# A change to a kernel

A Trainium2 kernel in raw Bass. Each change is traced through the code before it is run; then its result is given, and at the end why.

## The inputs

From the reference program:

~~~python
D_MODEL = 1024
BATCH = 1
SEQ = 512
DEPTH = 2
N_EVEN = (DEPTH + 1) // 2
N_ODD = DEPTH // 2
NORM_EPS = 1e-6
SSD_HEAD_DIM = 64
SSD_HEADS = 16
SSD_GROUPS = 2
SSD_HEADS_PER_GROUP = SSD_HEADS // SSD_GROUPS
SSD_STATE = 128
SSD_CHUNK = 128
CONV_WIDTH = 4
D_SSM = SSD_HEADS * SSD_HEAD_DIM
CONV_DIM = D_SSM + 2 * SSD_GROUPS * SSD_STATE
GLA_HEADS = 4
GLA_KEY_DIM = D_MODEL // 2
GLA_VAL_DIM = D_MODEL
GLA_HEAD_K = GLA_KEY_DIM // GLA_HEADS
GLA_HEAD_V = GLA_VAL_DIM // GLA_HEADS
GLA_GATE_RANK = 16
GLA_GATE_NORM = 16.0
GLA_CHUNK = 64
IN_SIZES = (D_SSM, CONV_DIM, SSD_HEADS, GLA_KEY_DIM, GLA_KEY_DIM, GLA_VAL_DIM, GLA_VAL_DIM, GLA_GATE_RANK)
IN_COLS = sum(IN_SIZES)
MIX_WIDTH = D_SSM + GLA_VAL_DIM
MLA_HEADS = 16
MLA_NOPE = 64
MLA_ROPE = 32
MLA_V = 64
MLA_Q_RANK = 384
MLA_KV_RANK = 256
ROPE_THETA = 10000.0
ATTN_BLOCK = 128
FFN_HIDDEN = -(-(8 * D_MODEL) // (3 * 256)) * 256
DEPTH_2 = 1
HG_HEADS = 8
HG_DK = 128
HG_DV = 128
HG_CHUNK = 64
RET_HEADS = 4
def setup_inputs(seed=0):
    out = dict(first_inputs(seed))
    for name, value in second_inputs(seed + 1).items():
        if name != "x":
            out[name + "_2"] = value
    return out
def setup_inputs(seed=0):
    import zlib
    import numpy as np
    out = dict(_drawn_inputs(seed))
    spreads = {}
    factors = {'ssd_norm': 2.933,
     'gla_norm': 3.985,
     'mix_norm_odd': 5.926,
     'q_lora_norm': 8.0,
     'kv_lora_norm': 6.973,
     'q_nope_norm': 8.0,
     'q_rope_norm': 8.0,
     'k_nope_norm': 8.0,
     'k_rope_norm': 8.0,
     'norm_mix_w_2': 3.226,
     'hg_norm_w_2': 24.043,
     'norm_ffn_w_2': 27.424,
     'final_norm_w_2': 7.752}
    for name, (base, spread) in spreads.items():
        noise = np.random.default_rng([zlib.crc32(name.encode()), seed]).standard_normal(out[name].shape)
        drawn = base * np.exp(spread * noise) if base else spread * noise
        out[name] = jnp.asarray(drawn.astype(out[name].dtype))
    for name, factor in factors.items():
        out[name] = (out[name] * factor).astype(out[name].dtype)
    return out
~~~

## The kernel

This version passes the check below. Parts that the changes do not touch are left out, as marked.

~~~python
import math
from contextlib import ExitStack, nullcontext
import numpy as np
import concourse.bass as bass
from concourse import mybir
F32 = mybir.dt.float32
F32R = mybir.dt.float32r
I32 = mybir.dt.int32
U32 = mybir.dt.uint32
ALU = mybir.AluOpType
ACT = mybir.ActivationFunctionType
AX = mybir.AxisListType
P = 128
T = 512
# ... lines 15 to 26 left out
        self.sem = ctx.enter_context(nc.semaphore(name))
        self.base = 0
    def at(self, n):
        return self.base + n
# ... lines 31 to 41 left out
def const_table():
# ... lines 43 to 54 left out
    for name, top, low in (("q_sum_even", 1.5, 3.0), ("q_sum_odd", 3.0, 1.5)):
        out[name] = np.where(s[None, :] < 64, top, low).astype(f) * out["ones64"]
    keep = np.ones((P, T), f)
    keep[:, ::P] = 0.0
    out["keep"] = keep
# ... lines 60 to 64 left out
    out["mla_sin"] = np.tile(np.sin(ang), (8, 1)).astype(f)
    scale = f(96.0 ** -0.5)
    flat, cos, sin = np.full((64, T), scale, f), out["mla_cos"][0:32] * scale, out["mla_sin"][0:32] * scale
    sin = np.concatenate([-sin[0:16], sin[16:32]])
    out["q_trig_even"] = np.concatenate([flat, cos, sin]).astype(f)
    out["q_trig_odd"] = np.concatenate([cos, sin, flat]).astype(f)
# ... lines 71 to 73 left out
    out["ret_sin"] = np.sin(ang).astype(f)
# ... lines 75 to 101 left out
class Core:
    def __init__(self, nc, ctx, dram):
# ... lines 104 to 109 left out
        self.w_hi = self.sb(ctx, "w_hi", [P, PARTS], F32R)
        self.w_lo = self.sb(ctx, "w_lo", [P, PARTS], F32R)
# ... lines 112 to 119 left out
        self.ps = ctx.enter_context(nc.psum_tensor("ps", [P, 8, T], F32))
# ... lines 121 to 180 left out
        at, n = CONST_AT[name]
        return self.dram["consts"][:, at:at + n]
RS = 7
def start(c, block, x_dram, then, weight, sq):
    at = CONST_AT["ident"][0]
# ... lines 186 to 200 left out
    def _(pool):
        pool.sem_inc(c.lo_done.sem, 2)
        for s in range(2):
            piece = slice(s * SLOT, s * SLOT + D)
            pool.wait_ge(c.hi_done.sem, c.hi_done.at(s + 1))
            pool.tensor_tensor(c.w_lo[:, piece], c.ring[:, piece], c.w_hi[:, piece].bitcast(F32), ALU.subtract
# ... lines 207 to 319 left out
    at = slice(SLOT, SLOT + width)
# ... lines 321 to 323 left out
def low_second(c, pool, width):
    at = slice(SLOT, SLOT + width)
    pool.wait_ge(c.hi_done.sem, c.hi_done.at(2))
    pool.tensor_tensor(c.w_lo[:, at], c.ring[:, at], c.w_hi[:, at].bitcast(F32), ALU.subtract).then_inc(c.lo_done.sem, 1)
class Normal:
# ... lines 329 to 349 left out
    def gpsimd(self, pool):
        c = self.c
        if self.width:
            at = slice(SLOT, SLOT + self.width)
            pool.wait_ge(c.hi_done.sem, c.hi_done.at(2))
            pool.tensor_tensor(c.w_lo[:, at], c.ring[:, at], c.w_hi[:, at].bitcast(F32), ALU.subtract
# ... lines 356 to 396 left out
def start_pieces(c, block, then, more=None):
# ... lines 398 to 406 left out
    def _(pool):
        if then:
            pool.sem_inc(c.lo_done.sem, 2)
        for s, piece in enumerate(then):
            at = slice(s * SLOT, s * SLOT + piece.shape[1])
            pool.wait_ge(c.hi_done.sem, c.hi_done.at(s + 1))
            pool.tensor_tensor(c.w_lo[:, at], c.ring[:, at], c.w_hi[:, at].bitcast(F32), ALU.subtract
# ... lines 414 to 418 left out
        at = slice(s * SLOT, s * SLOT + piece.shape[1])
        arrived(act, (c.slot0_loaded, c.slot1_loaded), s, s)
        act.copy(c.w_hi[:, at], c.ring[:, at]).then_inc(c.hi_done.sem, 1)
def passes(pe, out, w_hi, w_lo, x_hi, x_lo, start, stop):
    pe.matmul(out, w_hi, x_hi, start=start, stop=False)
    pe.matmul(out, w_hi, x_lo, start=False, stop=False)
    return pe.matmul(out, w_lo, x_hi, start=False, stop=stop)
def low_last(c, pe, out, w_hi, w_lo, x_hi, x_lo, n, start, stop, low):
    for k in range(n):
        at = slice(k * P, (k + 1) * P)
# ... lines 429 to 431 left out
    for k in range(n):
        mm = pe.matmul(out, w_lo[:, k * P:(k + 1) * P], x_hi(k), start=False, stop=stop and k == n - 1)
# ... lines 434 to 443 left out
def linear_block(c, ctx, w, kt, nb, hi, lo, dst, add, src, then, beside, root_of, normal, more, extra=(), rest=0,
# ... lines 445 to 481 left out
    with opened(c, run) as block:
# ... lines 483 to 566 left out
        def _(pool):
# ... lines 568 to 575 left out
            def one(i, r, q, m, s):
                pool.wait_ge(c.hi_done.sem, c.hi_done.at(1) + m)
                pool.tensor_tensor(half(c.w_lo, s), raw(s), half(c.w_hi, s).bitcast(F32), ALU.subtract
# ... lines 579 to 596 left out
            def low_then(s):
                nw = then[s].shape[1]
                pool.wait_ge(c.hi_done.sem, c.hi_done.at(1 + s + total))
                pool.tensor_tensor(half(c.w_lo, s, nw), raw(s, nw), half(c.w_hi, s, nw).bitcast(F32), ALU.subtract
# ... lines 601 to 609 left out
        def _(pe):
            if head:
                pe.sem_inc(c.piece_free.sem, 2)
            def one(i, r, q, m, s, first=False, second=False):
# ... lines 614 to 622 left out
                if plain:
                    mm = low_last(c, pe, c.ps[:, bank0 + r, :], half(c.w_hi, s), half(c.w_lo, s), lambda k: hi(q * pt + k),
                                  lambda k: lo(q * pt + k), pt, q == 0, q == np_ - 1, c.lo_done.at(3) + m)
                for k in range(0 if plain else pt):
# ... lines 627 to 637 left out
                    mm = passes(pe, c.ps[:, bank0 + r, :], half(c.w_hi, s)[:, at], half(c.w_lo, s)[:, at],
# ... lines 639 to 717 left out
def linear_tokens(c, w, kt, nb, hi, lo, dst, beside=None, run=None, head=True):
# ... lines 719 to 737 left out
    with opened(c, run) as block:
# ... lines 739 to 757 left out
        def _(pool):
            if not loads:
                pool.sem_inc(c.lo_done.sem, 2)
            def one(i, r, q, m, s):
                at = slice(s * SLOT, s * SLOT + wd)
                pool.wait_ge(c.hi_done.sem, c.hi_done.at(1) + m)
                pool.tensor_tensor(c.w_lo[:, at], c.ring[:, s * SLOT:s * SLOT + wd], c.w_hi[:, at].bitcast(F32), ALU.subtract
# ... lines 765 to 767 left out
        def _(pe):
            if head:
                pe.sem_inc(c.piece_free.sem, 2)
            def one(i, r, q, m, s, first=False):
                pe.wait_ge(c.lo_done.sem, c.lo_done.at(3) + m)
                for t in range(NCH):
                    if q == 0 and not first:
                        pe.wait_ge(c.bank_free.sem, c.bank_free.at(1 + t) + i * NCH)
                    tt = slice(t * P, (t + 1) * P)
                    for k in range(2):
                        at = slice(s * SLOT + k * T, s * SLOT + (k + 1) * T)
                        mm = passes(pe, c.ps[:, 4 * (r ^ flip) + t, :], hi(2 * q + k)[:, tt], lo(2 * q + k)[:, tt],
                                    c.w_hi[:, at], c.w_lo[:, at], q == 0 and k == 0, q == np_ - 1 and k == 1)
# ... lines 781 to 810 left out
class Beside:
# ... lines 812 to 838 left out
    def low(self, pool, m):
        c = self.c
        pool.wait_ge(c.hi_done.sem, c.hi_done.at(1 + m))
        pool.tensor_tensor(self.slot(c.w_lo, m), self.slot(c.ring, m), self.slot(c.w_hi, m).bitcast(F32), ALU.subtract
# ... lines 843 to 848 left out
    def products(self, pe, parts):
        c = self.c
        for n in range(self.part, self.part + parts):
# ... lines 852 to 863 left out
            for j in (2 * (k - DT), 2 * (k - DT) + 1):
                mm = pe.matmul(out, self.slot(c.w_lo, m)[:, j * P:(j + 1) * P], self.hi(j), start=False, stop=j == DT - 1)
# ... lines 866 to 868 left out
    def keep(self, act, m):
        c = self.c
        act.wait_ge(c.piece_free.sem, c.piece_free.at(3 + m))
        act.copy(self.dst(m), c.ps[:, self.banks[m % 2], :]).then_inc(c.bank_free.sem, 1)
        if m + 2 < self.nb:
            self.high(act, m + 2)
# ... lines 875 to 928 left out
class StateSpace:
# ... lines 930 to 947 left out
    def rows(self, ctx):
# ... lines 949 to 953 left out
        self.keep = c.sb(ctx, "keep", [NH, T])
# ... lines 955 to 966 left out
    def sync(self, sp, m):
        c, d = self.c, self.c.dram
        if m == 0:
            sp.dma_start(self.keep[:], c.const("keep")[0:NH, :]).then_inc(self.keep_loaded.sem, 16)
# ... lines 971 to 1005 left out
    def vector(self, dve, i):
        c = self.c
        if i == 0:
# ... lines 1009 to 1019 left out
            dve.tensor_tensor_scan(self.acum[:], self.keep[:], self.a[:], 0.0, ALU.mult, ALU.add).then_inc(self.acum_made.sem, 1)
# ... lines 1021 to 1049 left out
def ssd(c, z, xbc, state, then):
# ... lines 1051 to 1054 left out
    with ExitStack() as ctx:
# ... lines 1056 to 1059 left out
        S = c.sb(ctx, "state", [P, NG, CARRY, T])
# ... lines 1061 to 1068 left out
        with nc.Block() as block:
# ... lines 1070 to 1163 left out
            def _(pool):
# ... lines 1165 to 1177 left out
                pool.tensor_tensor(c.w_lo[:, 0:D], c.ring[:, 0:D], c.w_hi[:, 0:D].bitcast(F32), ALU.subtract
# ... lines 1179 to 1259 left out
def forget_attention(c, q, k, F, v, out, roots, gate, masks, masks_loaded, fill):
# ... lines 1261 to 1263 left out
    with ExitStack() as ctx:
# ... lines 1265 to 1268 left out
        S = c.sb(ctx, "S", [P, 2, CARRY, P])
# ... lines 1270 to 1273 left out
        moved, grown, kept, base_kept = tally("moved"), tally("grown"), tally("kept"), tally("base_kept")
# ... lines 1275 to 1297 left out
        with nc.Block() as block:
# ... lines 1299 to 1302 left out
            def _(pe):
# ... lines 1304 to 1309 left out
                def scores(h, l):
# ... lines 1311 to 1315 left out
                    if l < MASKED:
                        n = level(h, l) - 1
                        if n >= 2:
                            pe.wait_ge(kept.sem, kept.at(n - 1))
# ... lines 1320 to 1391 left out
            def _(act):
# ... lines 1393 to 1415 left out
                fill.keep(act, 0)
                fill.keep(act, 1)
                fill.silu(act, 0)
                fill.keep(act, 2)
                fill.silu(act, 1)
                for a in range(0, H - 2, 2):
                    keep_turn(a)
                    keep_turn(a + 1)
                    fill.keep(act, 3 + a)
# ... lines 1425 to 1431 left out
                    if a < H - 4:
                        fill.keep(act, 4 + a)
# ... lines 1434 to 1448 left out
            def _(dve):
# ... lines 1450 to 1472 left out
                def keep(h, l):
                    n = level(h, l) - 1
                    dve.wait_ge(level_done.sem, level_done.at(n + 1))
                    if n < 4:
                        dve.wait_ge(zeroed.sem, zeroed.at(1))
                        dve.wait_ge(masks_loaded.sem, masks_loaded.at(16))
                    if l == 0 and h >= 4:
                        dve.wait_ge(summed.sem, summed.at(h - 3))
                    masked(h, l, n % 2).then_inc(kept.sem, 1)
# ... lines 1482 to 1501 left out
                for a in range(0, H, 2):
                    decay(a, 0)
                    decay(a + 1, 0)
                    for l in range(1, LV + 1):
                        for h in (a, a + 1):
                            if l <= MASKED:
                                keep(h, l - 1)
# ... lines 1509 to 1544 left out
    c.spend(H * MASKED, level_done, kept)
# ... lines 1546 to 1634 left out
def direct_attention(c, x, v, out, gate, then):
    nc = c.nc
    H, W = 4, 2 * P
    with ExitStack() as ctx:
        kendT = c.sb(ctx, "kendT", [P, 2, T])
        S = c.sb(ctx, "S", [P, 2, 3, W])
        sq = c.sb(ctx, "sq", [P, 2, T])
        tally = c.tally
        scored, kept, turned, turn_kept = tally("scored"), tally("kept"), tally("turned"), tally("turn_kept")
# ... lines 1644 to 1646 left out
        with nc.Block() as block:
# ... lines 1648 to 1653 left out
            def _(pe):
                def cut(t, j):
                    return t[:, j * P:(j + 1) * P]
                def scores(h):
                    if h >= 2:
                        pe.wait_ge(kept.sem, kept.at(2 * (h - 1)))
# ... lines 1660 to 1681 left out
                def outputs(h):
                    pe.wait_ge(kept.sem, kept.at(2 * h + 2))
# ... lines 1684 to 1750 left out
            def _(dve):
                def keep(h):
                    dve.wait_ge(scored.sem, scored.at(h + 1))
                    if h >= 2:
                        dve.wait_ge(summed.sem, summed.at(h - 1))
                    chunks = lambda t, rows: t[rows, h % 2, :].rearrange("p (j t) -> p j t", t=P)
                    up, down = slice(0, 64), slice(64, P)
                    dve.copy_predicated(chunks(x.A, up), x.later[up, :].unsqueeze(1).broadcast_to([64, NCH, P]),
                                        chunks(c.ps, up)).then_inc(kept.sem, 1)
                    dve.copy_predicated(chunks(x.A, down)[:, :, 64:P],
                                        x.later[down, 64:P].unsqueeze(1).broadcast_to([64, NCH, 64]),
                                        chunks(c.ps, down)[:, :, 64:P]).then_inc(kept.sem, 1)
# ... lines 1763 to 1775 left out
                keep(0)
                for h in range(H):
                    if h + 1 < H:
                        keep(h + 1)
# ... lines 1780 to 1782 left out
            def _(pool):
                pool.sem_inc(c.lo_done.sem, 2)
                pool.wait_ge(c.hi_done.sem, c.hi_done.at(1))
                pool.tensor_tensor(c.w_lo[:, 0:D], c.ring[:, 0:D], c.w_hi[:, 0:D].bitcast(F32), ALU.subtract
# ... lines 1787 to 1793 left out
    c.spend(2 * H, kept, o_free, o_squared, gated)
    c.spend(CARRY * H, s_summed, s_made)
    c.started = (2, 1)
class GatedGates:
    def __init__(self, c, ctx, small, B):
        self.c, self.small, self.B = c, small, B
        self.keep = c.sb(ctx, "keep", [P, T])
# ... lines 1801 to 1807 left out
        self.loads = [(self.w2[32:48, :], c.dram["gla_gk_w2"], self.w2_loaded),
                      (self.keep[:], c.const("keep"), self.keep_loaded)]
# ... lines 1810 to 1832 left out
    def vector(self, dve, i):
        c, low = self.c, self.low
        if 4 <= i < 8:
# ... lines 1836 to 1846 left out
            dve.tensor_tensor_scan(self.B[:, k, :], self.keep[:], low[:, k, :], 0.0, ALU.mult, ALU.add
# ... lines 1848 to 1934 left out
def swiglu(c, layer, then, x_in, run, weight, ahead):
# ... lines 1936 to 1941 left out
    with ExitStack() as ctx:
        hid_hi = c.sb(ctx, f"hid_hi{layer}", [P, HT, T], F32R)
        hid_lo = c.sb(ctx, f"hid_lo{layer}", [P, HT, T], F32R)
        with ExitStack() as inner:
# ... lines 1946 to 1948 left out
            with nullcontext(run) as block:
# ... lines 1950 to 1990 left out
                def _(pool):
                    def low(p, m):
                            u, at = m % 2, slice((2 * (m % 2) + m // 2) * D, (2 * (m % 2) + m // 2 + 1) * D)
                            pool.wait_ge(c.hi_done.sem, c.hi_done.at(1 + m) + p * 4)
                            pool.tensor_tensor(c.w_lo[:, at], c.ring[:, u * SLOT:u * SLOT + D], c.w_hi[:, at].bitcast(F32),
# ... lines 1996 to 2006 left out
                    pool.tensor_tensor(c.w_lo[:, 0:DW], c.ring[:, 0:DW], c.w_hi[:, 0:DW].bitcast(F32), ALU.subtract
                                       ).then_inc(c.lo_done.sem, 1)
                @block.tensor
                def _(pe):
                    def tile(m, k):
                        w0 = (2 * (m % 2) + m // 2) * D
                        at = slice(w0 + k * P, w0 + (k + 1) * P)
                        return passes(pe, c.ps[:, (m + 2) % 4, :], c.w_hi[:, at], c.w_lo[:, at], hh(k), hl(k), k == 0, k == DT - 1)
                    def piece(p, m):
# ... lines 2016 to 2018 left out
                        mm = low_last(c, pe, c.ps[:, (m + 2) % 4, :], c.w_hi[:, w0], c.w_lo[:, w0], hh, hl, DT, True, True,
# ... lines 2020 to 2078 left out
def latent_attention(c, then, q, oq, x_in, run):
# ... lines 2080 to 2087 left out
    with ExitStack() as ctx:
        tally = c.tally
        mats_loaded, trig_loaded = tally("mats_loaded"), tally("trig_loaded")
        made, kept, tiles_read = tally("made"), tally("kept"), tally("tiles_read")
        lat_squared, lat_summed, lat_log, lat_rs = (
            tally("lat_squared"), tally("lat_summed"), tally("lat_log"), tally("lat_rs"))
        lat_normed, lat_high, lat_split = tally("lat_normed"), tally("lat_high"), tally("lat_split")
        rope_swapped, rope_turned, rope_made, rope_copied = (
            tally("rope_swapped"), tally("rope_turned"), tally("rope_made"), tally("rope_copied"))
        k_squared, k_summed, k_log, k_rs, k_normed = (
            tally("k_squared"), tally("k_summed"), tally("k_log"), tally("k_rs"), tally("k_normed"))
        q_squared, q_summed, q_log, q_rs, q_normed = (
            tally("q_squared"), tally("q_summed"), tally("q_log"), tally("q_rs"), tally("q_normed"))
        scored, masked, max_made, exp_done = tally("scored"), tally("masked"), tally("max_made"), tally("exp_done")
        turned, turn_kept, weighed = tally("turned"), tally("turn_kept"), tally("weighed")
        inverted, o_kept, o_turned, o_high, o_low = (
            tally("inverted"), tally("o_kept"), tally("o_turned"), tally("o_high"), tally("o_low"))
        key = c.sb(ctx, "k_heads", [P, HEADS, T])
        v = c.sb(ctx, "v", [P, NCH, D])
        trigs = c.sb(ctx, "q_trig", [P, 2, T])
        spare = c.sb(ctx, "spare", [P, T])
        mats = c.sb(ctx, "mats", [P, len(MATS), P])
        nm = c.sb(ctx, "neg_max", [P, 4])
        sm = c.sb(ctx, "row_sum", [P, 8])
        mat = {name: mats[:, m, :] for m, name in enumerate(MATS)}
        lat = v[:].rearrange("p j (a t) -> p (j a) t", t=T)
        kv_hi, kv_lo = c.h_hi[:, 3:5, :], c.h_lo[:, 3:5, :]
        cos, sin, rot = lat[:, 6, :], lat[:, 7, :], q[:, 7, :]
        tail = c.ring[:, PARTS - T:PARTS]
        q_sq = [lat[:, k, :] for k in (0, 1, 3, 4, 5, 7)] + [tail, spare[:]]
        probs = [c.ring[:, at:at + T] for at in (2 * T, 3 * T, SLOT + 2 * T)]
        turns = [tail, spare[:]]
        heads_out = [trigs[:, s, :].rearrange("p (i n) -> p i n", i=NCH) for s in range(2)]
        def kept_at(x):
# ... lines 2122 to 2127 stand in the diff
                at = CONST_AT[MATS[0]][0]
                sp.wait_ge(c.bank_free.sem, c.bank_free.at(2))
                sp.wait_ge(c.squares_added.sem, c.squares_added.at(DT - 1))
                sp.dma_start(mats[:].rearrange("p m n -> p (m n)"), d["consts"][:, at:at + len(MATS) * P]
                             ).then_inc(mats_loaded.sem, 16)
                for p in range(2, np_):
                    if p == 4:
                        for dst, name in ((cos, "mla_cos"), (sin, "mla_sin"), (trigs[:, 0, :], TRIG[0]), (trigs[:, 1, :], TRIG[1])):
                            sp.dma_start(dst, c.const(name)).then_inc(trig_loaded.sem, 16)
                    s = p % 2
                    sp.wait_ge(c.lo_done.sem, split_at(p - 2))
                    sp.dma_start(c.ring[:, s * SLOT:s * SLOT + pieces[p].shape[1]], pieces[p]).then_inc(loaded[s].sem, 16)
                for s, piece in enumerate(then):
                    sp.wait_ge(c.lo_done.sem, split_at(np_ - 1))
                    sp.dma_start(c.ring[:, s * SLOT:s * SLOT + piece.shape[1]], piece).then_inc(loaded[s].sem, 16)
            @block.gpsimd
            def _(pool):
                def low(p):
                    at = slice(p % 2 * SLOT, p % 2 * SLOT + pieces[p].shape[1])
                    pool.wait_ge(c.hi_done.sem, c.hi_done.at(p + 1))
                    pool.tensor_tensor(c.w_lo[:, at], c.ring[:, at], c.w_hi[:, at].bitcast(F32), ALU.subtract
                                       ).then_inc(c.lo_done.sem, 1)
                x_in.last_added(pool)
                low_second(c, pool, 2 * D)
                for p in range(2, 6):
                    low(p)
                pool.wait_ge(rope_made.sem, rope_made.at(1))
# ... lines 2155 to 2163 left out
                for s, piece in enumerate(then):
                    at = slice(s * SLOT, s * SLOT + piece.shape[1])
                    pool.wait_ge(c.hi_done.sem, c.hi_done.at(np_ + s + 1))
                    pool.tensor_tensor(c.w_lo[:, at], c.ring[:, at], c.w_hi[:, at].bitcast(F32), ALU.subtract
                                       ).then_inc(c.lo_done.sem, 1)
            @block.tensor
            def _(pe):
                def latent(x):
                    if x % 2 == 0:
                        pe.wait_ge(c.lo_done.sem, split_at(x // 2))
                    if x >= 2:
                        pe.wait_ge(kept.sem, kept_at(x - 2))
                    w0 = x // 2 % 2 * SLOT + x % 2 * D
                    for k in (3, 4, 0, 1, 2, 5, 6, 7):
                        at = slice(w0 + k * P, w0 + (k + 1) * P)
                        mm = passes(pe, c.ps[:, x % 2, :], c.w_hi[:, at], c.w_lo[:, at], hh(k), hl(k), k == 3, k == 7)
# ... lines 2180 to 2187 left out
                def keys(i):
# ... lines 2189 to 2191 left out
                    if i < 2 or i >= 4:
                        pe.wait_ge(kept.sem, kept_at(4 + i if i < 2 else 2 + i))
                    for k in range(2):
                        at = slice(SLOT + (2 * i + k) * P, SLOT + (2 * i + k + 1) * P)
                        mm = passes(pe, c.ps[:, i % 4, :], c.w_hi[:, at], c.w_lo[:, at], kv_hi[:, k, :], kv_lo[:, k, :],
                                    k == 0, k == 1)
                    mm.then_inc(made.sem, 1)
                def key_sum(i):
                    if i == 0:
                        pe.wait_ge(lat_normed.sem, lat_normed.at(6))
                    if i == 3:
                        pe.wait_ge(rope_turned.sem, rope_turned.at(1))
                    if i >= 4:
                        pe.wait_ge(k_normed.sem, k_normed.at(2 * (i - 3)))
                    pe.wait_ge(k_squared.sem, k_squared.at(i + 1))
                    pe.matmul(c.ps[:, 4 + i % 4, :], mat["ones64"], q[:, 8 + i, :], start=True, stop=True
                              ).then_inc(k_summed.sem, 1)
                def query(h):
                    p = 4 + h // 4
                    if h == 0:
                        pe.wait_ge(lat_split.sem, lat_split.at(5))
                    if h % 4 == 0:
                        pe.wait_ge(c.lo_done.sem, split_at(p))
                    pe.wait_ge(kept.sem, kept_at(10 + h))
                    for k in range(3):
                        w0 = p % 2 * SLOT + (h % 4 * 3 + k) * P
                        at = slice(w0, w0 + P)
                        mm = passes(pe, c.ps[:, h % 4, :], c.w_hi[:, at], c.w_lo[:, at], hh(k), hl(k), k == 0, k == 2)
                    mm.then_inc(made.sem, 1)
                def query_sum(h):
                    if h < 4:
                        pe.wait_ge(k_normed.sem, k_normed.at(2 * (h + 5)))
                    else:
                        pe.wait_ge(q_normed.sem, q_normed.at(h - 3))
# ... lines 2226 to 2239 stand in the diff
                    h, i = items[n]
                    if n < 3:
                        pe.wait_ge(kept.sem, kept_at(34 + n))
                    else:
                        pe.wait_ge(exp_done.sem, exp_done.at(n - 2))
                    if i == 0:
                        pe.wait_ge(q_normed.sem, q_normed.at(h + 1))
                    if n == 0:
                        pe.wait_ge(k_normed.sem, k_normed.at(HEADS))
                        pe.wait_ge(rope_copied.sem, rope_copied.at(2))
                    pe.matmul(c.ps[:, n % 3, 0:(i + 1) * P], q[:, h, i * P:(i + 1) * P], key[:, h, 0:(i + 1) * P],
                              start=True, stop=True).then_inc(scored.sem, 1)
                def turn(n):
                    i = items[n][1]
                    if n == 0:
                        pe.wait_ge(kept.sem, kept_at(37))
                    if n == 1:
                        pe.wait_ge(q_normed.sem, q_normed.at(HEADS))
                    pe.wait_ge(exp_done.sem, exp_done.at(n + 1))
                    if n >= 2:
                        pe.wait_ge(turn_kept.sem, turn_kept.at(n - 1))
                    for j in range(i + 1):
                        mm = pe.transpose(c.ps[:, 3 + n % 2, j * P:(j + 1) * P], probs[n % 3][:, j * P:(j + 1) * P], c.ident)
                    mm.then_inc(turned.sem, 1)
                def weigh(n):
                    h, i = items[n]
                    pe.wait_ge(turn_kept.sem, turn_kept.at(n + 1))
# ... lines 2267 to 2279 left out
                def first_latents():
                    pe.wait_ge(c.lo_done.sem, split_at(0))
                    for x in range(2):
                        for k in range(DT):
                            if x == 0:
                                x_in.ready(pe, k)
                            elif k == DT // 2:
                                x_in.sum(pe)
                            at = slice(x * D + k * P, x * D + (k + 1) * P)
                            mm = passes(pe, c.ps[:, x, :], c.w_hi[:, at], c.w_lo[:, at], hh(k), hl(k), k == 0, k == DT - 1)
                        mm.then_inc(made.sem, 1)
                first_latents()
                pe.wait_ge(mats_loaded.sem, mats_loaded.at(16))
                for x in range(2, 6):
                    latent(x)
                    if x == 2:
                        latent_sum(4, c.ones, (0, 1))
                    if x == 3:
                        latent_sum(5, mat["ones32"], (2,))
                for i in range(8):
                    keys(i)
                    if i == 1:
                        latent_sum(6, c.ones, (3, 4, 5))
                    if i == 3:
                        pe.wait_ge(lat_normed.sem, lat_normed.at(3))
                        pe.matmul(c.ps[:, 7, :], mat["swap"], lat[:, 2, :], start=True, stop=True).then_inc(rope_swapped.sem, 1)
                for g in range(4):
                    for r in range(4):
                        if g < 2:
                            key_sum(4 * g + r)
                        else:
# ... lines 2311 to 2326 stand in the diff
                    turn(n)
                    if n:
                        weigh(n - 1)
                    if n % 8 == 3 and n > 8:
                        turn_out(n // 8 - 1)
                weigh(ni - 1)
                turn_out(7)
            @block.scalar
            def _(act):
                def high(p, s, width):
                    at = slice(s * SLOT, s * SLOT + width)
                    act.copy(c.w_hi[:, at], c.ring[:, at]).then_inc(c.hi_done.sem, 1)
                def high_piece(p):
                    s = p % 2
                    act.wait_ge(loaded[s].sem, loaded[s].at(16 * (p // 2 + 1)))
                    act.wait_ge(made.sem, made.at(used[p - 2]))
                    high(p, s, pieces[p].shape[1])
                def latent_square(k):
                    act.wait_ge(kept.sem, kept_at(k))
                    act.activation(q[:, k, :], lat[:, k, :], ACT.Square).then_inc(lat_squared.sem, 1)
                def latent_log(g):
                    act.wait_ge(lat_summed.sem, lat_summed.at(g + 1))
                    act.activation(c.ps[:, 4 + g, :], c.ps[:, 4 + g, :], ACT.Ln, bias=c.eps[:],
                                   scale=1.0 / (256, 32, 384)[g]).then_inc(lat_log.sem, 1)
                def latent_exp(g):
                    act.wait_ge(lat_log.sem, lat_log.at(g + 1))
                    act.activation(c.ps[:, 4 + g, :], c.ps[:, 4 + g, :], ACT.Exp, scale=-0.5).then_inc(lat_rs.sem, 1)
                def latent_high(dst, k, n):
# ... lines 2355 to 2368 left out
                def query_square(h):
                    act.wait_ge(kept.sem, kept_at(14 + h))
# ... lines 2371 to 2373 left out
                def query_rs(tiles):
                    for h in tiles:
                        act.wait_ge(q_summed.sem, q_summed.at(h + 1))
                        act.activation(c.ps[:, 4 + h % 4, :], c.ps[:, 4 + h % 4, :], ACT.Ln, bias=c.eps[:]
                                       ).then_inc(q_log.sem, 1)
                    for h in tiles:
                        act.wait_ge(q_log.sem, q_log.at(h + 1))
                        act.activation(c.ps[:, 4 + h % 4, :], c.ps[:, 4 + h % 4, :], ACT.Exp, scale=-0.5
                                       ).then_inc(q_rs.sem, 1)
# ... lines 2383 to 2407 left out
                high_piece(3)
                latent_square(3)
                latent_log(1)
                latent_exp(0)
                latent_exp(1)
                latent_square(4)
                act.wait_ge(tiles_read.sem, tiles_read.at(1))
                for k in range(2):
                    latent_high(kv_hi[:, k, :], k, k)
                latent_square(5)
                high_piece(4)
                for i in range(4):
                    key_square(i)
                latent_log(2)
                latent_exp(2)
                key_square(4)
                key_square(5)
                for k in range(3):
                    latent_high(hh(k), 3 + k, 2 + k)
                key_square(6)
                key_square(7)
                for g in range(4):
                    high_piece(5 + g)
                    if g < 2:
                        key_rs(range(4 * g, 4 * g + 4))
                    else:
                        query_rs(range(4 * (g - 2), 4 * (g - 2) + 4))
# ... lines 2435 to 2443 stand in the diff
                        exp(n + 2)
                    if n in (4, 6):
                        s = n // 2 - 2
                        act.wait_ge(loaded[s].sem, loaded[s].at(16 * ((np_ + 1 - s) // 2 + 1)))
                        act.wait_ge(made.sem, made.at(38))
                        high(np_ + s, s, then[s].shape[1])
                    if n % 8 == 4 and n > 8:
                        out_high(n // 8 - 1)
                out_high(7)
            @block.vector
            def _(dve):
                ch = Chain(c.dve_chain, dve)
                def keep(x, dst, bank):
                    dve.wait_ge(made.sem, made.at(x + 1))
                    dve.tensor_copy(dst, c.ps[:, bank, :]).then_inc(kept.sem, 1)
                def keep_latent(x):
                    dve.wait_ge(made.sem, made.at(x + 1))
                    dve.tensor_tensor(lat[:, x, :], c.ps[:, x % 2, :], c.r[:], ALU.mult).then_inc(kept.sem, 1)
                def latent_norm(k):
                    name, col, g = (("kv_lora_norm", 0, 0), ("kv_lora_norm", 1, 0), ("k_rope_norm", 0, 1),
                                    ("q_lora_norm", 0, 2), ("q_lora_norm", 1, 2), ("q_lora_norm", 2, 2))[k]
                    dve.wait_ge(kept.sem, kept_at(k))
                    dve.wait_ge(lat_rs.sem, lat_rs.at(g + 1))
                    dve.scalar_tensor_tensor(lat[:, k, :], lat[:, k, :], c.col(name, col), c.ps[:, 4 + g, :],
                                             ALU.mult, ALU.mult).then_inc(lat_normed.sem, 1)
                def latent_low(dst, hi, k, n):
                    dve.wait_ge(lat_high.sem, lat_high.at(n + 1))
                    dve.tensor_tensor(dst, lat[:, k, :], hi.bitcast(F32), ALU.subtract).then_inc(lat_split.sem, 1)
                def keep_keys(i):
                    dve.wait_ge(k_squared.sem, k_squared.at(i + 1))
                    dve.tensor_copy(key[0:64, 2 * i, :], c.ps[0:64, i % 4, :]).then_inc(kept.sem, 1)
                    dve.tensor_copy(key[64:P, 2 * i + 1, :], c.ps[64:P, i % 4, :]).then_inc(kept.sem, 1)
                def norm_keys(i):
                    dve.wait_ge(kept.sem, kept_at(6 + i))
                    dve.wait_ge(k_rs.sem, k_rs.at(i + 1))
                    for odd, rows in ((0, slice(0, 64)), (1, slice(64, P))):
                        t = key[rows, 2 * i + odd, :]
                        at = COL_AT["k_nope_norm"][0]
                        dve.scalar_tensor_tensor(t, t, c.cols[rows, at:at + 1], c.ps[rows, 4 + i % 4, :],
                                                 ALU.mult, ALU.mult).then_inc(k_normed.sem, 1)
                def keep_query(h):
                    dve.wait_ge(made.sem, made.at(15 + h))
                    dve.tensor_tensor(q[:, h, :], c.ps[:, h % 4, :], trigs[:, h % 2, :], ALU.mult
                                      ).then_inc(kept.sem, 1)
                def norm_query(h):
                    dve.wait_ge(kept.sem, kept_at(14 + h))
# ... lines 2490 to 2497 stand in the diff
                    block_ = c.ps[:, n % 3, i * P:(i + 1) * P]
                    dve.tensor_tensor(block_, block_, mat["future"], ALU.add).then_inc(masked.sem, 1)
                    if beside is not None:
                        invert(beside)
                    dve.wait_ge(masked.sem, masked.at(n + 1))
                    dve.reduce_max(nm[:, n % 4:n % 4 + 1], c.ps[:, n % 3, 0:(i + 1) * P], AX.X, negate=True
                                   ).then_inc(max_made.sem, 1)
                def invert(n):
                    s = sm[:, n % 8:n % 8 + 1]
                    dve.wait_ge(exp_done.sem, exp_done.at(n + 1))
                    dve.reciprocal(s, s).then_inc(inverted.sem, 1)
                def keep_out(n):
                    h, i = items[n]
                    dve.wait_ge(inverted.sem, inverted.at(n + 1))
                    dve.wait_ge(weighed.sem, weighed.at(n + 1))
                    k = h // 2
                    if n % 8 == 0 and k >= 2:
                        dve.wait_ge(o_turned.sem, o_turned.at(k - 1))
                    dve.tensor_scalar(heads_out[k % 2][:, i, h % 2 * 64:h % 2 * 64 + 64], c.ps[:, 5 + n % 2, 0:64],
                                      sm[:, n % 8:n % 8 + 1], None, ALU.mult).then_inc(o_kept.sem, 1)
                def out_low(k):
                    dve.wait_ge(o_high.sem, o_high.at(k + 1))
                    dve.tensor_tensor(oq[:, 2 * k + 1, :], c.ps[:, 7, :], oq[:, 2 * k, :].bitcast(F32), ALU.subtract
                                      ).then_inc(o_low.sem, 1)
                dve.wait_ge(c.rstd_done.sem, c.rstd_done.at(1))
                for x in range(4):
                    keep_latent(x)
                for k in range(3):
                    latent_norm(k)
                keep_latent(4)
                for k in range(2):
                    latent_low(kv_lo[:, k, :], kv_hi[:, k, :], k, k)
# ... lines 2530 to 2535 stand in the diff
                keep_keys(5)
                for k in range(3):
# ... lines 2538 to 2574 stand in the diff
                    elif n >= 2:
                        invert(n - 2)
                    if n >= 2:
                        keep_out(n - 2)
                    if n % 8 == 5 and n > 8:
                        out_low(n // 8 - 1)
                for n in (ni - 2, ni - 1):
                    invert(n)
                    keep_out(n)
                out_low(7)
                dve.wait_ge(o_low.sem, o_low.at(8))
                ch.close()
    c.hi_done.close(np_)
    c.lo_done.close(np_ + 2)
    c.slot0_loaded.close(16 * ((np_ + 1) // 2))
    c.slot1_loaded.close(16 * (np_ // 2))
    x_in.close(False)
    c.bank_free.close(2)
    c.started = (2, 2)
def mla(c, x_in, run, joint):
    d = c.dram
    with ExitStack() as ctx:
        q = c.sb(ctx, "q_heads", [P, HEADS, T])
        oq = c.over(q, "o_heads", [P, HEADS, T], F32R)
        latent_attention(c, first_pieces(d["w_o"]), q, oq, x_in, run)
        run = joint.pop_all()
        run.close()
        x_out = Input(c, ctx, lambda k: c.col("ffn_norm1", k))
# ... lines 2603 to 2634 left out
class Rotary:
    def __init__(self, c, ctx, qk):
        self.c, self.qk = c, qk
        self.cos = c.sb(ctx, "cos", [P, T])
        self.sin = c.sb(ctx, "sin", [P, T])
        self.decay = c.sb(ctx, "gammas", [P, 4, T])
        self.tmp = c.sb(ctx, "rotary", [P, 2, T])
        self.trig_loaded, self.decay_loaded = c.tally("trig_loaded"), c.tally("gammas_loaded")
        self.by_sin, self.by_cos, self.turned = c.tally("by_sin"), c.tally("by_cos"), c.tally("turned")
        self.loads = ([(self.cos[:], c.const("ret_cos"), self.trig_loaded), (self.sin[:], c.const("ret_sin"), self.trig_loaded)]
                      + [(self.decay[:, h, :], c.const(f"ret_decay{h}"), self.decay_loaded) for h in range(4)])
    def vector(self, dve):
        dve.wait_ge(self.trig_loaded.sem, self.trig_loaded.at(32))
# ... lines 2648 to 2651 left out
    def turn(self, dve, pairs):
        tmp = self.tmp
        for n in pairs:
# ... lines 2655 to 2657 left out
            dve.tensor_tensor(tmp[:, 0, :], x1, self.sin[:], ALU.mult).then_inc(self.by_sin.sem, 1)
            dve.tensor_tensor(tmp[:, 1, :], x2, self.sin[:], ALU.mult).then_inc(self.by_sin.sem, 1)
# ... lines 2660 to 2665 left out
    def close(self):
        self.c.spend(32, self.trig_loaded)
# ... lines 2668 to 2969 left out
def peer_stream(c, hh, hl, out):
    nc, d = c.nc, c.dram
    w = d["w_peer_q"]
    with ExitStack() as ctx:
# ... lines 2974 to 3007 left out
        top = c.sb(ctx, "largest", [P, 32])
# ... lines 3009 to 3051 left out
        with nc.Block() as block:
# ... lines 3053 to 3140 left out
            def _(act):
# ... lines 3142 to 3156 left out
                def gelu(n, i, kept=True):
                    act.wait_ge(c.mm_done.sem, c.mm_done.at(5 + NQ) + n)
                    if kept:
# ... lines 3160 to 3192 left out
                for i in range(4):
                    high(NQ + 2 + i, (i + 2) % 4)
                    gelu(i, i, kept=i >= 2)
# ... lines 3196 to 3268 left out
            def _(pool):
                def low(m, i):
                    pool.wait_ge(c.hi_done.sem, c.hi_done.at(1) + m)
                    pool.tensor_tensor(at_slot(c.w_lo, i), at_slot(c.ring, i), at_slot(c.w_hi, i).bitcast(F32), ALU.subtract
# ... lines 3273 to 3307 left out
            def _(pe):
                pe.sem_inc(c.mm_done.sem, 4)
                def project(m, i, x0=0, first=False):
# ... lines 3311 to 3319 left out
                    for k in range(DT):
                        mm = pe.matmul(to, c.w_lo[:, at[k]], hh(k)[:, x0:T], start=False, stop=k == DT - 1)
# ... lines 3322 to 3394 left out
                def add(n, i, first=False):
                    pe.wait_ge(v_lo_done.sem, v_lo_done.at(1) + n)
                    pe.wait_ge(weight_lo_done.sem, weight_lo_done.at(5) + n)
                    for k, bank in enumerate(SUM_BANK):
# ... lines 3399 to 3405 left out
                        mm = passes(pe, c.ps[:, bank, :], weight_hi[:, i, tok], weight_lo[:, i, tok], c.w_hi[:, at],
                                    c.w_lo[:, at], first, False)
# ... lines 3408 to 3416 left out
                for k, bank in enumerate(SUM_BANK):
                    t, half = k // 2, k % 2
                    tok = slice(t * P, (t + 1) * P)
                    for i in (2, 3):
# ... lines 3421 to 3424 left out
                        mm = passes(pe, c.ps[:, bank, :], weight_hi[:, i, tok], weight_lo[:, i, tok], c.w_hi[:, at],
                                    c.w_lo[:, at], False, i == 3)
                    mm.then_inc(sum_done.sem, 1)
            @block.vector
            def _(dve):
# ... lines 3430 to 3487 left out
                ch.link(dve.tensor_copy(top[:], heads[:, :, 0]))
                dve.tensor_tensor(heads, heads, top[:].unsqueeze(2).broadcast_to([P, 32, K16]), ALU.subtract
# ... lines 3490 to 3527 left out
                def v_low(n, i):
                    dve.wait_ge(c.hi_done.sem, c.hi_done.at(1 + VP) + n)
                    dve.tensor_tensor(at_slot(c.w_lo, i), at_slot(c.ring, i), at_slot(c.w_hi, i).bitcast(F32), ALU.subtract
# ... lines 3531 to 3696 left out
~~~

## The check

Each version is built for the chip and then run in the instruction-level simulator with its race detector on. The run must end, and the outputs must be finite and agree with the reference within bounds. A version can fail by a data race, a semaphore race, a deadlock, NaN or inf, wrong values, a read of memory that it has not written, or a refusal by the build. The simulator fills memory that was never written with NaN and refuses most reads of bytes that still belong to an earlier tile. The race detector takes semaphore waits and drains, with what follows from them, as order. Queue order serves between TensorE's matmuls and transposes, except in the row-tile case below; on another engine it does not order a compute instruction's write after an earlier compute instruction's read, whatever the distance. It also counts as data races, when nothing orders them, two engines on one PSUM bank and 32-partition quadrant, reads included; two matmuls from different row tiles of one tiling mode into one bank and quadrant; and two Pool instructions in which different Q7 cores both read or both write the same 16 partitions, the cores being counted from each operand's start partition. A wait on an engine's compute instruction covers its earlier compute instructions. Most reads of SBUF or PSUM bytes last written under another tensor's name are refused, padding included.

## Change 1, to the kernel above

~~~diff
--- before.py
+++ after.py
@@ -2122,6 +2122,7 @@
             return kept.at(x + 1 if x < 6 else 2 * x - 4 if x < 14 else x + 9)
         def split_at(p):
             return c.lo_done.at(3 + p)
+        VALUES = (1, 3, 0, 2, 4, 5, 6, 7)
         with nullcontext(run) as block:
             @block.sync
             def _(sp):
@@ -2226,14 +2227,15 @@
                     pe.wait_ge(q_squared.sem, q_squared.at(h + 1))
                     pe.matmul(c.ps[:, 4 + h % 4, :], mat[("q_sum_even", "q_sum_odd")[h % 2]], q_sq[h % 8],
                               start=True, stop=True).then_inc(q_summed.sem, 1)
-                def value(o):
-                    if o == 0:
+                def value(x):
+                    o = VALUES[x]
+                    if x == 0:
                         pe.wait_ge(c.lo_done.sem, split_at(8))
-                    pe.wait_ge(kept.sem, kept_at(26 + o))
+                    pe.wait_ge(kept.sem, kept_at(26 + x))
                     tt = slice(o % 4 * P, (o % 4 + 1) * P)
                     for k in range(2):
                         at = slice((o // 4 * 2 + k) * T, (o // 4 * 2 + k + 1) * T)
-                        mm = passes(pe, c.ps[:, o % 4, :], kv_hi[:, k, tt], kv_lo[:, k, tt], c.w_hi[:, at], c.w_lo[:, at],
+                        mm = passes(pe, c.ps[:, x % 4, :], kv_hi[:, k, tt], kv_lo[:, k, tt], c.w_hi[:, at], c.w_lo[:, at],
                                     k == 0, k == 1)
                     mm.then_inc(made.sem, 1)
                 def score(n):
@@ -2311,16 +2313,20 @@
                             query_sum(4 * (g - 2) + r)
                     for r in range(4):
                         query(4 * g + r)
+                value(0)
+                value(1)
                 for r in range(4):
                     query_sum(8 + r)
-                for o in range(6):
-                    value(o)
-                for r in range(4):
-                    query_sum(12 + r)
+                for x in range(2, 6):
+                    value(x)
+                query_sum(12)
+                score(0)
+                query_sum(13)
+                score(1)
                 value(6)
+                query_sum(14)
+                query_sum(15)
                 value(7)
-                score(0)
-                score(1)
                 for n in range(ni):
                     if n + 2 < ni:
                         score(n + 2)
@@ -2435,9 +2441,10 @@
                     for r in range(4):
                         query_square(4 * g + r)
                 query_rs(range(8, 12))
-                query_rs(range(12, 16))
                 exp(0)
+                query_rs(range(12, 14))
                 exp(1)
+                query_rs(range(14, 16))
                 for n in range(ni):
                     keep_turn(n)
                     if n + 2 < ni:
@@ -2490,8 +2497,9 @@
                     dve.wait_ge(q_rs.sem, q_rs.at(h + 1))
                     dve.scalar_tensor_tensor(q[:, h, :], q[:, h, :], c.col(("q_norm_even", "q_norm_odd")[h % 2]),
                                              c.ps[:, 4 + h % 4, :], ALU.mult, ALU.mult).then_inc(q_normed.sem, 1)
-                def keep_value(o):
-                    keep(30 + o, v[:, o % 4, o // 4 * T:(o // 4 + 1) * T], o % 4)
+                def keep_value(x):
+                    o = VALUES[x]
+                    keep(30 + x, v[:, o % 4, o // 4 * T:(o // 4 + 1) * T], x % 4)
                 def top(n, beside=None):
                     i = items[n][1]
                     dve.wait_ge(scored.sem, scored.at(n + 1))
@@ -2530,6 +2538,9 @@
                 keep_latent(5)
                 for i in range(4):
                     keep_keys(i)
+                dve.wait_ge(trig_loaded.sem, trig_loaded.at(64))
+                dve.wait_ge(rope_swapped.sem, rope_swapped.at(1))
+                dve.tensor_tensor(rot, c.ps[:, 7, :], sin, ALU.mult).then_inc(rope_turned.sem, 1)
                 for k in range(3):
                     latent_norm(3 + k)
                 keep_keys(4)
@@ -2538,37 +2549,31 @@
                     latent_low(hl(k), hh(k), 3 + k, 2 + k)
                 keep_keys(6)
                 keep_keys(7)
-                dve.wait_ge(trig_loaded.sem, trig_loaded.at(64))
-                dve.wait_ge(rope_swapped.sem, rope_swapped.at(1))
-                dve.tensor_tensor(rot, c.ps[:, 7, :], sin, ALU.mult).then_inc(rope_turned.sem, 1)
                 ch.link(dve.tensor_tensor(lat[:, 2, :], lat[:, 2, :], cos, ALU.mult))
                 dve.wait_ge(rope_turned.sem, rope_turned.at(1))
                 dve.tensor_tensor(lat[:, 2, :], lat[:, 2, :], rot, ALU.add).then_inc(rope_made.sem, 1)
-                for h in range(4):
+                for h in range(8):
+                    norm_keys(h)
                     keep_query(h)
-                for i in range(4):
-                    norm_keys(i)
-                for g in range(1, 4):
+                for g in range(2, 4):
                     for r in (0, 2):
                         keep_query(4 * g + r)
                         keep_query(4 * g + r + 1)
-                        if g == 1:
-                            norm_keys(4 + r)
-                            norm_keys(5 + r)
-                        else:
-                            norm_query(4 * (g - 2) + r)
-                            norm_query(4 * (g - 2) + r + 1)
+                        norm_query(4 * (g - 2) + r)
+                        norm_query(4 * (g - 2) + r + 1)
                 for r in (0, 2):
                     keep_value(r)
                     keep_value(r + 1)
                     norm_query(8 + r)
                     norm_query(9 + r)
-                for o in range(4, 8):
-                    keep_value(o)
+                keep_value(4)
+                keep_value(5)
+                top(0)
+                top(1)
+                keep_value(6)
+                keep_value(7)
                 for h in range(12, 16):
                     norm_query(h)
-                top(0)
-                top(1)
                 for n in range(ni):
                     if n + 2 < ni:
                         top(n + 2, n - 2 if n >= 2 else None)
~~~

### Trace

**Step 1. Hunks in order.**
- `VALUES = (1, 3, 0, 2, 4, 5, 6, 7)`: a permutation of value tiles.
- `value(x)`: operands come from `o = VALUES[x]`; bank is `x % 4`, wait is `kept_at(26 + x)`, and the slot-0 wait sits at `x == 0`.
- PE tail: `value(0)`, `value(1)` precede `query_sum(8..11)`; then values 2–5, sum 12, score 0, sum 13, score 1, value 6, sums 14 and 15, value 7.
- ACT: `exp(0)`, `query_rs(12, 13)`, `exp(1)`, `query_rs(14, 15)`.
- `keep_value(x)`: destination by `o`, bank and count by `x`.
- DVE: the `rot` product moves up to just after `keep_keys(3)`.
- DVE: `norm_keys(h)`, `keep_query(h)` alternate for h = 0..7; `top(0)`, `top(1)` move before `keep_value(6)`.

**Step 2. Does the `kept` count still match?** The increments are 6 latents (1–6), keys 2 each (7–22), queries (23–38), values (39–46). `kept_at(14)=23`, `kept_at(29)=38`, `kept_at(30)=39`, `kept_at(37)=46`. The new DVE code keeps queries 0..15 in order and then x = 0..7 in order, so the numbers hold. `made` is 6+8+16 = 30 before values, so `keep(30 + x)` waits for 31+x, the x-th value. These agree.

**Step 3. Is the earlier `rot` product safe?** It needs `sin` (`lat[:, 7, :]`), bank 7 and `q[:, 7, :]`. `trig_loaded.at(64)` and `rope_swapped.at(1)` come before it. SP issues the trig loads at p = 4, after lo_done waits for pieces 0 and 1, which need no later DVE work. PE issues the swap after `keys(3)` with `lat_normed.at(3)`, and DVE did norms 0–2 earlier. The printed writers of q before this are latent squares 0–5; key sums read 8–15, so q[7] is free.

The next write of bank 7 is `key_sum(3)`, which waits `rope_turned.at(1)`. The cos product on lat 2 follows the same DVE waits, and the add keeps its `rope_turned` wait. `keep_query(7)` overwrites `rot` after made 22; PE's query(7) waited kept 26, a later DVE instruction than the add, so that write after read is ordered.

**Step 4. Can norm/keep alternation lock up?** `norm_keys(0)` needs `k_rs` 1. ACT reaches `key_rs(0..3)` after `high_piece(5)`, which needs made for piece 3 (all keys) and the load of piece 5. Pool does `low(5)` before its rope wait, and nothing there needs `keep_query(0)`. PE issues key_sums 0–3 before query 0; key_sum 3 needs `rope_turned` and its `k_squared`, neither of which needs a norm of the keys.

Then `norm_keys(4)` needs `key_rs(4..7)`. ACT first does `high_piece(6)` (query 3 made) and squares 0–3, which need keeps 0–3. DVE performed those before `norm_keys(4)`. PE's `key_sum(7)` waits `k_normed.at(8)`, that is `norm_keys(3)`, also earlier.

Last trip: `norm_keys(7)` follows `keep_query(6)`, whose query(6) is in group 1. `query_sum(3)` waits k_normed 16, after which nothing circles back. The body of `key_rs` is left out; even if it handles its four tiles as one batch, no cycle forms.

**Step 5. Query banks.** `query(4)` uses bank 0 and waits `kept_at(14)=23`, the keep of query 0; `query(8)` waits 27. `key_sum(4)` on bank 4 waits `k_normed.at(2)`. Both readers are waited for.

**Step 6. Does a kept value overwrite a square still needed?** `v` and `lat` are the same bytes: tile o lies at lat index 2(o%4)+o//4. So x = 0..7 writes lat 2, 6, 0, 4, 1, 3, 5, 7. The squares lie in `q_sq`: lat 0, 1, 3, 4, 5, 7, tail, spare.
- x = 0, 1 (lat 2, 6): not square buffers. Lat 6 is cos, read by DVE long before, ordered through made 32. Lat 2 is the rope key.
- x = 2..5 (lat 0, 4, 1, 3): these hold squares 8, 11, 9, 10. `value(2)` follows `query_sum(8..11)` on PE, and made 33 covers earlier matmuls.
- x = 6 (lat 5): square 12; `value(6)` follows `query_sum(12)`.
- x = 7 (lat 7): square 13; `value(7)` follows `query_sum(13)`.

The permutation exactly fits the new order. Squares 14 and 15 sit in tail and spare, which `keep_turn` reuses; `turn(0)` comes after `query_sum(15)`.

**Step 7. Lat 2 against the rope copies.** Could `keep_value(0)` overwrite lat 2 while rope is still being copied? The copying lines are left out, in the Pool body after `rope_made`. `value(0)` waits `split_at(8)`, Pool's increment for piece 8. With the copies before it in that queue, as the printed position shows, the wait covers them.

**Step 8. Value banks.** x = 0..3 use banks 0–3 and wait kept 35–38 (queries 12–15). x = 4..7 wait 39–42 (values 0–3). `score(0)` on bank 0 waits `kept_at(34)=43`, value 4; `score(1)` waits 44; `score(2)` waits 45; `turn(0)` on bank 3 waits 46. Each names the last reader of its bank.

**Step 9. Tail progress across three engines.** DVE: keeps 0, 1, norms 8, 9, keeps 2, 3, norms 10, 11. The norms need `query_rs(8..11)`, ahead of `exp(0)` on ACT; sums 8–11 need q_normed 5–8, given by norms 4–7 in the previous group. Value 4 waits kept 39, value 5 waits 40: done.

`query_sum(12)` needs q_normed 9, then score 0 needs kept 43. DVE keeps 4 and 5, then runs `top(0)` with scored 1, releasing `exp(0)`. `query_sum(13)` needs q_normed 10; score 1 needs 44; `top(1)` and `exp(1)` follow. ACT's `query_rs(12, 13)` needs only q_summed 14, and sums 14, 15 need q_normed 11, 12, already given. `keep_value(6)`, `keep_value(7)` and norms 12–15 then complete. No cycle.

**Step 10. Early exp.** `probs[0]` and `probs[1]` lie in the ring within slot 0, under raw piece 8. Does exp write before Pool reads? Its max comes from score 0, and PE passed `split_at(8)` before value 0, so both conversions are finished. The body of `exp` is left out.

Sum banks: 12→4, 13→5, 14→6, 15→7. `turn(1)` on bank 4 waits q_normed 16, covering the norms of 12–15 before weigh and turn_out use 5–7. Early scores touch banks 0 and 1 while DVE and ACT use them only after scored and max_made; query_rs works on 4–7. Pairs on one bank stay ordered, as the Trainium skill's PSUM page requires.

**Step 11. Weigh inputs.** PE waited for kept 46 in `turn(0)` before any weigh; all eight v tiles are in their original positions by `o`. Score 0 still waits `k_normed.at(HEADS)` and `rope_copied.at(2)`.

**Step 12. Weighing.** No fault was found. The riskiest access is `keep_value` writing over the squares in `lat`; it is closed by `value(2)` following sums 8–11 and `value(6)` following sums 12 and 13, with `made` waited for. The residual doubt is the omitted Pool, `key_rs` and `exp` lines. The forecast is a pass.

Verdict before the run: it passes the check (chance of passing: 89 in 100).

### Result

The version passed the check. It also gave the right result on a Trainium2 chip.

## Why change 1 passed

A near version failed with a data race:

~~~text
RaceCondition: Single-core race (core 0)
WRITE(v_61) without proper synchronization with prior op READ(v_61) which is PE instruction #3736, but this WRITE is only synchronized with PE instructions through #3729.
Prior Instruction I-5464 :  PE Matmult wait:S[acum_stored_2]>=25 out=[dt.float32@ps_set+2048:[[4096, 128], [1, 512]]] in=[dt.float32@v_61_set:[[4096, 128], [1, 512]], dt.float32@mats_64_set+512:[[768, 128], [1, 128]]] start_tensor_calc=True stop_tensor_calc=True tile_size=(128, 128) tile_position=(0, 0)  update:S[keep_loaded_1]++1
[cut]
~~~

From that version to this one (the hunks that bear on the fault; 2 others are left out):

~~~diff
--- before.py
+++ after.py
@@ -2123,4 +2123,5 @@
         def split_at(p):
             return c.lo_done.at(3 + p)
+        VALUES = (1, 3, 0, 2, 4, 5, 6, 7)
         with nullcontext(run) as block:
             @block.sync
@@ -2227,12 +2228,13 @@
                     pe.matmul(c.ps[:, 4 + h % 4, :], mat[("q_sum_even", "q_sum_odd")[h % 2]], q_sq[h % 8],
                               start=True, stop=True).then_inc(q_summed.sem, 1)
-                def value(o):
-                    if o == 0:
+                def value(x):
+                    o = VALUES[x]
+                    if x == 0:
                         pe.wait_ge(c.lo_done.sem, split_at(8))
-                    pe.wait_ge(kept.sem, kept_at(26 + o))
+                    pe.wait_ge(kept.sem, kept_at(26 + x))
                     tt = slice(o % 4 * P, (o % 4 + 1) * P)
                     for k in range(2):
                         at = slice((o // 4 * 2 + k) * T, (o // 4 * 2 + k + 1) * T)
-                        mm = passes(pe, c.ps[:, o % 4, :], kv_hi[:, k, tt], kv_lo[:, k, tt], c.w_hi[:, at], c.w_lo[:, at],
+                        mm = passes(pe, c.ps[:, x % 4, :], kv_hi[:, k, tt], kv_lo[:, k, tt], c.w_hi[:, at], c.w_lo[:, at],
                                     k == 0, k == 1)
                     mm.then_inc(made.sem, 1)
@@ -2316,10 +2318,11 @@
                 for r in range(4):
                     query_sum(8 + r)
-                for o in range(2, 7):
-                    value(o)
+                for x in range(2, 6):
+                    value(x)
+                query_sum(12)
                 score(0)
-                query_sum(12)
                 query_sum(13)
                 score(1)
+                value(6)
                 query_sum(14)
                 query_sum(15)
@@ -2495,6 +2498,7 @@
                     dve.scalar_tensor_tensor(q[:, h, :], q[:, h, :], c.col(("q_norm_even", "q_norm_odd")[h % 2]),
                                              c.ps[:, 4 + h % 4, :], ALU.mult, ALU.mult).then_inc(q_normed.sem, 1)
-                def keep_value(o):
-                    keep(30 + o, v[:, o % 4, o // 4 * T:(o // 4 + 1) * T], o % 4)
+                def keep_value(x):
+                    o = VALUES[x]
+                    keep(30 + x, v[:, o % 4, o // 4 * T:(o // 4 + 1) * T], x % 4)
                 def top(n, beside=None):
                     i = items[n][1]
~~~

`v` and `lat` share bytes, so `keep_value` lands on the query squares that `query_sum` still reads. Value tile o goes to lat index 2(o%4)+o//4. Squares 8 to 13 lie at lat 0, 1, 3, 4, 5, 7.

The near version also issued two values before `query_sum(8)`, but in the order 0, 1. Value 0 goes to lat 0, which holds square 8. The message fits: the read is at `v_61` with no offset and its output starts at float 2048 of `ps`, which is bank 4, as in `query_sum(8)`. The write was ordered only through PE #3729, while the read is #3736. Seven instructions match six matmuls of `value(1)` and then the sum, so #3729 is likely the last matmul of `value(0)`, and the write likely `keep_value(0)`.

`VALUES = (1, 3, 0, 2, 4, 5, 6, 7)` puts o = 1 and 3 first, on lat 2 and 6, which hold no square. Lat 0, 4, 1, 3 follow sums 8 to 11; lat 5 follows `query_sum(12)`; lat 7 follows `query_sum(13)`. The `made` wait in `keep` then covers the reading matmul, by the check's rule that a wait on an engine's compute instruction covers its earlier compute instructions. The near order also put `value(6)` (lat 5) before `query_sum(12)`; whether that made a second race depends on where the near version's DVE queue had `keep_value(6)`, which is not printed: after `top(1)`, as here, the wait for `score(1)` would already cover that sum.

The trace in hindsight. Step 6 decided it: it mapped x = 0..7 to lat 2, 6, 0, 4, 1, 3, 5, 7 and set each against the squares, the very overlap on which the near version failed. Step 7 rested on the left-out Pool rope copies, step 4 on the `key_rs` body, step 10 on the `exp` body and step 6 partly on `keep_turn`. The pass settles those doubts for the checker, and the chip run gave the right result.

To carry over. When a tile's matmuls are moved ahead of other matmuls on one queue, map where the tile's evacuation writes, and check that every earlier reader of those bytes is issued on that queue before the matmul whose semaphore the evacuation waits for, or is covered by another wait.
